# A change to a kernel

A Trainium2 kernel in raw Bass. Each change is traced through the code before it is run; then its result is given, and at the end why.

## The inputs

From the reference program:

~~~python
D_MODEL = 1024
BATCH = 1
SEQ = 1024
DEPTH = 1
CHUNK = 64
LEFT_CHUNKS = 8
BAND = (LEFT_CHUNKS + 1) * CHUNK
D_MIX = D_MODEL
D_ATTN = D_MIX // 2
D_CONV = D_MIX - D_ATTN
HEAD_DIM = 64
N_HEADS = D_ATTN // HEAD_DIM
CONV_GROUPS = 8
CONV_WIDTH = 3
MAX_REL = 128
N_REL = 2 * MAX_REL + 1
D_FF = 2816
N_SUB = 3
FFN_RES = 0.5
EPS = 1e-6
NEG_INF = -1e30
kernel_name = "hybrid_chunked_attn_shortconv_macaron_adaln"
_drawn_inputs = setup_inputs
def setup_inputs(seed: int = 0) -> dict:
    key = jax.random.key(seed)
    ks = jax.random.split(key, 24)
    f32 = jnp.float32
    D, L = D_MODEL, DEPTH
    nrm = lambda k, shape, s: jax.random.normal(k, shape, f32) * s
    return {
        "x": nrm(ks[0], (BATCH, SEQ, D), 1.0),
        "c": nrm(ks[1], (BATCH, D), 1.0),
        "w_ada": nrm(ks[2], (L, D, N_SUB * 3 * D), 0.1 * D ** -0.5),
        "b_ada": nrm(ks[3], (L, N_SUB * 3 * D), 0.01),
        "g_norm": 1.0 + nrm(ks[4], (L, N_SUB, D), 0.02),
        "w_ffn1_in": nrm(ks[5], (L, D, 2 * D_FF), D ** -0.5),
        "w_ffn1_out": nrm(ks[6], (L, D_FF, D), D_FF ** -0.5),
        "w_in": nrm(ks[7], (L, D, 3 * D_ATTN + 3 * D_CONV), D ** -0.5),
        "q_norm_g": 1.0 + nrm(ks[8], (L, HEAD_DIM), 0.02),
        "k_norm_g": 1.0 + nrm(ks[9], (L, HEAD_DIM), 0.02),
        "rel_bias": nrm(ks[10], (L, N_HEADS, N_REL), 0.2),
        "w_conv": nrm(ks[11], (L, CONV_WIDTH, D_CONV), CONV_WIDTH ** -0.5),
        "b_conv": nrm(ks[12], (L, D_CONV), 0.01),
        "g_attn_out": 1.0 + nrm(ks[13], (L, D_ATTN), 0.02),
        "g_conv_out": 1.0 + nrm(ks[14], (L, D_CONV), 0.02),
        "w_out": nrm(ks[15], (L, D_MIX, D), D_MIX ** -0.5),
        "w_ffn2_in": nrm(ks[16], (L, D, 2 * D_FF), D ** -0.5),
        "w_ffn2_out": nrm(ks[17], (L, D_FF, D), D_FF ** -0.5),
        "g_final": 1.0 + nrm(ks[18], (L, D), 0.02),
    }
def setup_inputs(seed=0):
    import zlib
    import numpy as np
    out = dict(_drawn_inputs(seed))
    spreads = {}
    factors = {'q_norm_g': 7.396,
     'k_norm_g': 6.485,
     'b_conv': 8.0,
     'g_attn_out': 105.656,
     'g_conv_out': 117.761,
     'g_final': 24.434,
     'rel_bias': 3.398,
     'w_ffn2_in': 4.925,
     'w_ffn2_out': 4.928}
    for name, (base, spread) in spreads.items():
        noise = np.random.default_rng([zlib.crc32(name.encode()), seed]).standard_normal(out[name].shape)
        drawn = base * np.exp(spread * noise) if base else spread * noise
        out[name] = __import__('jax').numpy.asarray(drawn.astype(out[name].dtype))
    for name, factor in factors.items():
        out[name] = (out[name] * factor).astype(out[name].dtype)
    return out
~~~

## The kernel

This version passes the check below. Parts that the changes do not touch are left out, as marked.

~~~python
from contextlib import ExitStack
import concourse.bass as bass
from concourse import mybir
F32 = mybir.dt.float32
F32R = mybir.dt.float32r
ALU = mybir.AluOpType
ACT = mybir.ActivationFunctionType
P = 128
D = 1024
S = 1024
FF = 2816
HALVES = 2
T = S // HALVES
TT = T // P
KD = D // P
# ... lines 16 to 18 left out
KA = DA // P
HEADS = 8
# ... lines 21 to 23 left out
NBAND = LEFT * CHUNK // P + 1
BANDW = NBAND * P
MAX_REL = 128
EPS = 1e-6
NEG = -1e30
# ... lines 29 to 32 left out
NG = KF // 2
# ... lines 34 to 68 left out
def build(nc, xT, w_ada, c_row, small, w_f1i, w_f1o, w_mix, w_mo, w_f2i, w_f2o, bias_ext, g_attn, out):
# ... lines 70 to 73 left out
    def at(name, cols, dt, off):
        top[0] = max(top[0], off + cols * 4)
        return nc.alloc_sbuf_tensor_at(name, [P, cols], dt, offset=base + off)
    KB = 1024
    x = at("x", HALVES * KD * T, F32, 0)
    R_H = 32 * KB
    h_hi = at("h_hi", KD * T, F32R, R_H)
    h_lo = at("h_lo", KD * T, F32R, R_H + 16 * KB)
# ... lines 82 to 109 left out
    rsum = tiny("rsum", 2 * HEADS)
    rrec = tiny("rrec", HEADS)
    ssum = tiny("ssum", 1)
    yvar = tiny("yvar", 1)
    yr = tiny("yr", 1)
    qg = tiny("qg", 1)
    assert base + top[0] <= nc.sbuf_usable_end, (base + top[0], nc.sbuf_usable_end)
    gbuf = [[at(f"g{half}p{par}", 2 * T, F32, (8 * par + 4 * half) * KB) for half in range(2)] for par in range(2)]
    tt = at("tt", 4 * T, F32, 16 * KB)
    s_row = at("s_row", D, F32, 24 * KB)
    ada_w = [at("ada_w0", D, F32, 28 * KB), at("ada_w1", D, F32, R_T + 6 * KB)]
    cb = at("cb", 5 * 4 * KH * P * 2, F32R, R_HID)
    gz = [at(f"gz{half}", 2 * T, F32, 128 * KB + 4 * half * KB) for half in range(2)]
    tz = at("tz", 4 * T, F32, 136 * KB)
    ga1 = at("ga1", CW, F32, 144 * KB)
    ga2 = at("ga2", CW, F32, 148 * KB)
    ua1 = at("ua1", CW, F32, 152 * KB)
    ua2 = at("ua2", CW, F32, 156 * KB)
    s_w = at("s_w", CW, F32, R_T + 10 * KB)
    s5 = at("s5", 2 * T, F32, R_T)
    ada0 = at("ada0", ADA_START * D, F32, R_HID)
    START = 3
    start_ring = at("start_ring", START * T, F32, R_HID + 68 * KB)
    s_row0 = at("s_row0", D, F32, R_T)
    a11 = at("a11", HW, F32, 64 * KB)
    a21 = at("a21", HW, F32, 86 * KB)
    a22 = at("a22", HW, F32, 108 * KB)
    a12 = at("a12", HW, F32, 130 * KB)
    hz_hi = at("hz_hi", HW, F32R, 64 * KB)
    hz_lo = at("hz_lo", HW, F32R, 86 * KB)
    out_sb = at("out_sb", KD * T, F32, R_H)
    out_sb1 = at("out_sb1", KD * T, F32, R_H + 16 * KB)
    q_sb = at("q_sb", KA * T, F32, R_HID)
    k_sb = at("k_sb", KA * S, F32, R_HID + 8 * KB)
    v_sb = at("v_sb", (S // P) * DA, F32, R_HID + 24 * KB)
    yc = at("yc", KA * T, F32, R_HID + 40 * KB)
    y_hi = at("y_hi", KD * T, F32R, R_HID + 48 * KB)
    y_lo = at("y_lo", KD * T, F32R, R_HID + 64 * KB)
    cg = at("cg", KA * T, F32, R_HID + 48 * KB)
    UW = T + 2
    u_sb = at("u_sb", KA * UW, F32, R_HID + 56 * KB)
    ytok = at("ytok", DA, F32, R_HID + 80 * KB)
# ... lines 152 to 162 stand in the diff
    with ctx:
        pair = [ctx.enter_context(nc.psum_tensor(f"pair{i}", [P, 1024], F32)) for i in range(4)]
        bank = [pair[i // 2][:, (i % 2) * 512:(i % 2 + 1) * 512] for i in range(8)]
        tpair = pair[2]
        GATE_B = (4, 5, 6, 7)
        def y_bank(qt):
            return bank[7 - qt % 2]
        def sem(name):
            return ctx.enter_context(nc.semaphore(name))
        small_in = sem("small_in")
        crow_in = sem("crow_in")
        x_in = [sem("x_in0a"), sem("x_in0b"), sem("x_in1a"), sem("x_in1b")]
        ada0_in = [sem(f"ada0_in{g}") for g in range(9)]
        ada_in = [sem("ada_in0"), sem("ada_in1")]
        ada_done = sem("ada_done")
        ga1_in = sem("ga1_in")
        ga2_in = sem("ga2_in")
        ua1_in = sem("ua1_in")
        ua2_in = sem("ua2_in")
        s1_sum = sem("s1_sum")
        s2_sum = sem("s2_sum")
        s4_sum = sem("s4_sum")
        s3_sum = sem("s3_sum")
        u1_done = sem("u1_done")
        t1_done = sem("t1_done")
        t2_done = sem("t2_done")
        t3_done = sem("t3_done")
        t4_done = sem("t4_done")
        cb_hi_done = sem("cb_hi_done")
        cb_ready = sem("cb_ready")
        s1_copy = sem("s1_copy")
        s5_copy = sem("s5_copy")
        s2_copy = sem("s2_copy")
        first_mm = sem("first_mm")
        c12_done = sem("c12_done")
        c22_done = sem("c22_done")
        c11_done = sem("c11_done")
        silu1_done = sem("silu1_done")
        silu0_done = sem("silu0_done")
        hid1_done = sem("hid1_done")
        hid0_done = sem("hid0_done")
        ht_done = sem("ht_done")
# ... lines 205 to 240 left out
        h_free = sem("h_free")
# ... lines 242 to 244 left out
        qst_mm = sem("qst_mm")
        qvar_done = sem("qvar_done")
        qpow_done = sem("qpow_done")
        qrow_done = sem("qrow_done")
        qbc_done = sem("qbc_done")
        qr_done = sem("qr_done")
        qk_done = sem("qk_done")
        cg_done = sem("cg_done")
        cv_chain = sem("cv_chain")
        yc_done = sem("yc_done")
        halo_done = sem("halo_done")
        y_tmp = sem("y_tmp")
        y_hi_done = sem("y_hi_done")
        yc_ready = sem("yc_ready")
        grow_in = sem("grow_in")
        bias_in = [sem(f"bias_in{h}") for h in range(HEADS)]
        bias_ok = sem("bias_ok")
        qrev_done = sem("qrev_done")
        s_mm = sem("s_mm")
        s_done = sem("s_done")
        p_done = sem("p_done")
        t_mm = sem("t_mm")
        pt_done = sem("pt_done")
        pv_mm = sem("pv_mm")
        rrec_done = sem("rrec_done")
        yt_done = sem("yt_done")
        ysq_done = sem("ysq_done")
        yvar_done = sem("yvar_done")
        ypow_done = sem("ypow_done")
        yn_done = sem("yn_done")
        yT_mm = sem("yT_mm")
        ya_hi_done = sem("ya_hi_done")
        ya_ready = sem("ya_ready")
        oc_mm = sem("oc_mm")
        oa_mm = sem("oa_mm")
        xc_done = sem("xc_done")
        out_done = sem("out_done")
        out_stored = sem("out_stored")
        block = ctx.enter_context(nc.Block())
        def wc(tap, ct):
            return sm[:, SM_WC + tap * KA + ct:SM_WC + tap * KA + ct + 1]
        UNITS = TT * HEADS
# ... lines 287 to 296 stand in the diff
            return TT - 1 - i if mx == 0 else i
        def key_tiles(mx, i):
            return min(NBAND, TT * mx + tile_at(mx, i) + 1)
        def spair(s):
            return pair[s % 2]
        def s_buf(mx, s, n):
            if mx == 0:
                return col(k_sb, s % 4 * S + T, n)
            return col(s_sb, s % 2 * BANDW, n)
        def p_buf(mx, s, n):
# ... lines 307 to 312 stand in the diff
            return MX[mx] + MIX_CHUNKS + (OUT_CONV.index(m) if part == 0 else KD + m) // 2
        def mod_col(sub, part, k):
            return (3 * sub + part) * KD + k
        def shift(sub, k):
            f = mod_col(sub, 0, k)
            return mod[:, f:f + 1]
        def a_scale(sub, k):
            f = mod_col(sub, 1, k)
            return mod[:, f:f + 1]
        def gate(sub, k):
            f = mod_col(sub, 2, k)
            return mod[:, f:f + 1]
        def in_chunk(F, g, c):
            return FI[F] + (G0 + GC * (g - 1) if g else 0) + c
        def in_slot(F, c):
            return (c + 3 - 3 * F) % RING
        def out_slot(F, q):
            return (q + 2 + F) % RING
        def mix_slot(n):
            return (n - MX[0]) % RING
        def raw_slot(n):
            return (n - MX[0]) % RAW
        def in_free(g, c, n):
            return n - 2 if g >= 2 and c < 3 else n - 3
        def seven(F, g):
            return (NG - 1) * F + g
        def cb_hi(b, k):
            o = b * 4 * CW + k * T
            return cb[:, o:o + T]
        def cb_lo(b, k):
            o = b * 4 * CW + 2 * CW + k * T
            return cb[:, o:o + T]
        def xt(half, k):
            return col(x, (half * KD + k) * T, T)
        def out_w(c):
            return min(2 * T, HW - 2 * T * c)
        def hid_pos(s, c):
            if s < 5:
                o = (OC * s + c) % RING * CW
                return h_hi, h_lo, o
            return hz_hi, hz_lo, c * CW
        def stored(F, g):
# ... lines 355 to 364 left out
        def _(sp):
# ... lines 366 to 368 left out
            def ada_start(i, f):
                src = w_ada[bass.ds(f, 2)].rearrange("a p c -> p a c")
# ... lines 371 to 410 left out
            def ffn_loads(F):
# ... lines 412 to 416 left out
                for g in range(1, NG - 1):
# ... lines 418 to 437 left out
                    if F == 0 and g == 1:
                        sp.wait_ge(cb_ready, CBN)
                        row = bass.AP(c_row.tensor, 0, [[0, P], [1, D]])
# ... lines 441 to 472 left out
                sp.wait_ge(hs_out, stored(F, g - 1))
                hid_load(F, 4)
                hid_last(F)
                sp.wait_ge(hs_last, 16 * (F + 1))
                hid_load(F, 5)
                sp.wait_ge(w_used, n + 7)
                down_load(F, 3, a22, OC - 1, a22_in)
                for m in range(6, OQ):
                    if m == 8:
                        hid_store(F, g)
                        sp.wait_ge(hs_out, (48 * NG - 16) * (F + 1))
                        if F == 0:
                            sp.wait_ge(ada_done, ADA_TILES)
                        x_load(F, 0, 1, 0)
                    if m == 13:
                        x_load(F, 1, 0, KH)
                    if m == 18:
                        x_load(F, 2, 0, 0)
                    if m == 25:
                        x_load(F, 3, 1, KH)
                    hid_load(F, m)
                    c = m - OC - 2
                    if 0 <= c < OC:
                        down_load(F, 2, a12, c, a12_in)
                    c = m - 3 * OC - 2
                    if 0 <= c < OC:
                        sp.wait_ge(os4_sum, OC * F + c + 1)
                        sp.wait_ge(w_ready, FO[F] + 2 * OC + c + 1)
                        down_load(F, 3, a22, c, a22_in)
                    c = m - 3 * OC - 3
                    if 0 <= c < OC:
                        sp.wait_ge(w_ready, FO[F] + 3 * OC + c + 1)
                        down_load(F, 2, a12, c, a12_in)
            def mix_load(n, w, i):
                L = n - MX[0]
                if L < RAW:
                    sp.wait_ge(hid_ready, OQ - RAW + L + 1)
                else:
                    sp.wait_ge(w_ready, n - RAW + 1)
                src = w[bass.ds(i, 1)].rearrange("a p c -> (a p) c")
                sp.dma_start(col(raw, raw_slot(n) * CW, CW), src).then_inc(raw_in[raw_slot(n)], 16)
            def mix_loads(mx):
                b = MX[mx]
# ... lines 516 to 536 stand in the diff
            sp.dma_start(sm[:], small).then_inc(small_in, 16)
            row = bass.AP(c_row.tensor, 0, [[0, P], [1, D]])
            sp.dma_start(s_row0[:], row).then_inc(crow_in, 16)
            def x_start(i):
                a = i % 2 * KH * T
                sp.dma_start(col(x, i * KH * T, KH * T), xT[i // 2, :, a:a + KH * T]).then_inc(x_in[i], 16)
            x_start(0)
            x_start(1)
            ada_start(0, mod_col(0, 1, 0))
            ada_start(1, mod_col(0, 1, 2))
            ada_start(2, mod_col(0, 0, 0))
            ada_start(3, mod_col(0, 0, 2))
            group_load(0, 0, 0, ga1, ga1_in)
            group_load(0, 0, 2, ua1, ua1_in)
            x_start(2)
            x_start(3)
            ada_start(4, mod_col(0, 1, KH))
            ada_start(5, mod_col(0, 1, KH + 2))
            group_load(0, 0, 1, ga2, ga2_in)
            ada_start(6, mod_col(0, 0, KH))
            ada_start(7, mod_col(0, 0, KH + 2))
            group_load(0, 0, 3, ua2, ua2_in)
            sp.dma_start(col(ada0, ada_place(16) * D, D), w_ada[mod_col(0, 2, 0)]).then_inc(ada0_in[8], 16)
            ffn_loads(0)
            mix_loads(0)
            mix_loads(1)
            sp.wait_ge(ya_ready, 2 * TT)
            group_load(1, 0, 0, ga1, ga1_in)
            group_load(1, 0, 1, ga2, ga2_in)
            sp.wait_ge(w_ready, MX[1] + 31)
            group_load(1, 0, 2, ua1, ua1_in)
            sp.wait_ge(w_ready, MX[1] + 32)
            group_load(1, 0, 3, ua2, ua2_in)
            ffn_loads(1)
        @block.gpsimd
        def _(pool):
            nc.gpsimd.memset(ident[:], 0.0).then_inc(const_done, 1)
            nc.gpsimd.memset(mhalf[:], -0.5).then_inc(const_done, 1)
            nc.gpsimd.memset(one2[:], 1.0).then_inc(const_done, 1)
            pool.wait_ge(const_done, 3)
            nc.gpsimd.affine_select(out=ident[:], in_=ident[:], compare_op=ALU.not_equal, fill=1.0, base=0,
                                    pattern=[[-1, P]], channel_multiplier=1).then_inc(const_done, 1)
# ... lines 579 to 613 left out
                lo, hi = slice(0, T), slice(T, 2 * T)
                pool.wait_ge(hid1_done, G + 1)
                pool.wait_ge(hid0_done, CREDIT + G + 1)
                if g == 1:
                    pool.wait_ge(cb_ready, CBN * F + 20)
                if g > 1:
                    pool.wait_ge(hs_out, stored(F, g - 1))
                nc.gpsimd.tensor_tensor(t[:, 0:T], g0[:, lo], g1[:, lo], ALU.subtract).then_inc(ht_done, 1)
                nc.gpsimd.tensor_tensor(t[:, 2 * T:3 * T], g0[:, hi], g0[:, lo], ALU.subtract).then_inc(ht_done, 1)
                pool.wait_ge(ht_done, 4 * G + 1)
                nc.gpsimd.tensor_tensor(t[:, T:2 * T], g0[:, hi], t[:, 0:T], ALU.subtract).then_inc(ht_done, 1)
                pool.wait_ge(ht_done, 4 * G + 3)
                nc.gpsimd.tensor_tensor(t[:, 3 * T:4 * T], g1[:, hi], t[:, T:2 * T], ALU.subtract).then_inc(ht_done, 1)
            def groups(F):
                for g in range(1, NG):
                    sum_s1(F, g)
                    sum_s2(F, g)
                    sum_s4(F, g)
                    sum_s3(F, g)
                    hid_blocks(F, g - 1)
                hid_blocks(F, NG - 1)
            power(0)
            power(1)
            groups(0)
            power(NORM_OF_OUT[0][0])
            for mx in range(2):
                b, inn = MX[mx], MIX_CHUNKS
                nrm = NORM_IN_MIX[mx]
                power(nrm)
                for u in range(8):
                    g = 8 * mx + u
                    pool.wait_ge(qvar_done, g + 1)
                    pool.wait_ge(qbc_done, g) if g else None
                    pool.wait_ge(bc_done, nrm + 1) if u == 0 else None
                    nc.gpsimd.tensor_tensor(rinv[:], var[:], mhalf[:], ALU.pow).then_inc(qpow_done, 1)
                    pool.wait_ge(qpow_done, g + 1)
                    wide = bass.AP(rinv[:].tensor, rinv[:].offset, [list(rinv[:].ap[0]), [1, 2 * TT], [0, HD]])
                    nc.gpsimd.tensor_copy(qrow[:].rearrange("p (r d) -> p r d", d=HD), wide).then_inc(qrow_done, 1)
                def reverse_q(qt):
                    if qt == 0:
                        pool.wait_ge(qk_done, 8 * (mx + 1))
                    if qt >= 2:
# ... lines 656 to 674 stand in the diff
                    pool.wait_ge(w_hi_done, n + 1)
                    sl, rs = mix_slot(n) * CW, raw_slot(n) * CW
                    nc.gpsimd.tensor_tensor(col(w_lo, sl, CW), col(raw, rs, CW), col(w_hi, sl, CW).bitcast(F32),
                                            ALU.subtract).then_inc(w_ready, 1)
                def y_power(qt):
                    pool.wait_ge(yvar_done, TT * mx + qt + 1)
                    nc.gpsimd.tensor_tensor(yr[:], yvar[:], mhalf[:, 0:1], ALU.pow).then_inc(ypow_done, 1)
                out_lo(0)
                out_lo(1)
                power(NORM_CONV[mx])
                out_lo(2)
                out_lo(3)
# ... lines 687 to 699 stand in the diff
                    pool.wait_ge(sq_done, norm_sq(n) + 1 + m)
                    pool.wait_ge(acc_done, norm_acc(n) + 1 + m)
                    nc.gpsimd.tensor_tensor(acc[:], acc[:], sq[:], ALU.add).then_inc(acc_done, 1)
            power(7)
            groups(1)
            power(8)
            power(9)
        @block.scalar
        def _(act):
            def in_hi(F, g, c):
                G, n = NG * F + g, in_chunk(F, g, c)
                kind = (KINDS if g else FIRST_KINDS[F])[c]
                if kind == "A11":
                    act.wait_ge(ga1_in, 16 * (G + 1))
                    src = ga1
                elif kind == "A12":
                    act.wait_ge(ga2_in, 16 * (G + 1))
                    src = ga2
                elif kind == "A21":
                    act.wait_ge(ua1_in, 16 * (G + 1))
                    src = ua1
                elif kind == "A22":
                    act.wait_ge(ua2_in, 16 * (G + 1))
                    src = ua2
                elif kind == "S1":
                    act.wait_ge(s1_sum, seven(F, g))
                    src = s_w
                elif kind == "S2":
                    act.wait_ge(s2_sum, seven(F, g))
                    src = s_w
                elif kind == "S4":
                    act.wait_ge(s4_sum, seven(F, g))
                    src = s_w
                else:
                    act.wait_ge(s3_sum, seven(F, g))
                    src = ga1
                if n >= RING:
                    act.wait_ge(w_used, in_free(g, c, n))
                nc.scalar.copy(col(w_hi, in_slot(F, c) * CW, CW), src[:]).then_inc(w_hi_done, 1)
            def out_hi(F, q):
                s, c = q // OC, q % OC
                n = FO[F] + q
# ... lines 742 to 796 left out
            def h_part(inst, m, sub):
                act.wait_ge(h_tmp, KD * inst + m + 1)
                nc.scalar.activation(col(h_hi, m * T, T), tmp[:], ACT.Identity, bias=shift(sub, m)).then_inc(h_hi_done, 1)
# ... lines 800 to 803 left out
            def first_part(m):
                act.wait_ge(h_tmp, m + 1)
                nc.scalar.activation(col(h_hi, m * T, T), xt(0, m), ACT.Identity, bias=shift(0, m)).then_inc(h_hi_done, 1)
# ... lines 807 to 814 left out
            def block_hi(F, k):
                act.wait_ge(u1_done, KD * F + k + 1)
                dst = cb_hi(B12, k) if k < KH else cb_hi(B22, k - KH)
                nc.scalar.activation(dst, xt(1, k), ACT.Identity, bias=shift(2 * F, k)).then_inc(cb_hi_done, 1)
# ... lines 819 to 864 left out
            def groups(F):
                for g in range(1, NG):
                    last = g == NG - 1
# ... lines 868 to 882 left out
                    if last:
# ... lines 884 to 894 left out
                    if last:
# ... lines 896 to 964 left out
            for mx in range(2):
# ... lines 966 to 1003 left out
                def softmax(s):
                    qt, h = s // HEADS, s % HEADS
                    nb = key_tiles(mx, qt)
# ... lines 1007 to 1010 left out
                    sl = s_buf(mx, s, nb * P)
                    r = (qt % 2) * HEADS + h
                    nc.scalar.activation(sl, sl, ACT.Exp, scale=-1.0, bias=nmax[:, s % 4:s % 4 + 1],
# ... lines 1014 to 1019 left out
                def y_split(qt):
# ... lines 1021 to 1023 left out
                    src = bass.AP(yb[:].tensor, yb[:].offset + P - 1, [list(yb[:].ap[0]), [P, KA], [-1, P]])
# ... lines 1025 to 1029 left out
                for s in range(UNITS):
# ... lines 1031 to 1034 left out
                    if s in OUT_SPLITS[mx]:
                        mix_hi(b + MIX_CHUNKS + OUT_SPLITS[mx][s])
                    if s == CONV_SPREAD[mx]:
                        spread(NORM_CONV[mx], col(rstd, mx * T, T))
                    if s in CONV_SPLIT[mx]:
                        conv_part(CONV_SPLIT[mx].index(s))
                    if s % HEADS == 2 and s > HEADS:
                        y_square(s // HEADS - 1)
                    if s % HEADS == 6 and s > HEADS:
                        y_split(s // HEADS - 1)
# ... lines 1045 to 1048 left out
                if mx == 1:
                    for m in range(KH):
                        mix_hi(b + MIX_CHUNKS + KH + m)
                        act.wait_ge(h_tmp, KD * 3 + m + 1)
                        nc.scalar.activation(col(h_hi, m * T, T), xt(0, m), ACT.Identity, bias=shift(2, m))\
                            .then_inc(h_hi_done, 1)
                for m in range(KD):
                    if mx == 0:
                        h_part(2, m, 1)
                    elif m < KH:
                        k = KH + m
                        act.wait_ge(h_tmp, KD * 3 + k + 1)
                        nc.scalar.activation(col(h_hi, k * T, T), xt(0, k), ACT.Identity, bias=shift(2, k))\
# ... lines 1062 to 1087 left out
        def _(dve):
# ... lines 1089 to 1098 left out
            def out_lo(F, q):
                s, c = q // OC, q % OC
                kind = STEP_KINDS[s]
                src = {"A11": a11, "S3": a11, "S1": a22, "S2": a22, "A22": a22}.get(kind, a12)
                a, w, o = 2 * T * c, out_w(c), out_slot(F, q) * CW
                dve.wait_ge(w_hi_done, FO[F] + q + 1)
                nc.vector.tensor_tensor(col(w_lo, o, w), col(src, a, w), col(w_hi, o, w).bitcast(F32),
                                        ALU.subtract).then_inc(w_ready, 1)
# ... lines 1107 to 1275 left out
            def groups(F):
                for g in range(1, NG):
                    last = g == NG - 1
                    slots = ada_slots(g) if F == 0 else ()
                    t = ada_before(g)
                    for c in range(GC):
# ... lines 1282 to 1293 left out
                        elif not last:
                            in_lo(F, g + 1, c - 5)
                        elif c == 5:
                            out_lo(F, 0)
                            hid_lo(F, 0)
                        else:
                            out_lo(F, 1)
                            hid_lo(F, 1)
                            out_lo(F, 2)
# ... lines 1303 to 1348 left out
            def down(F):
                n0, n1 = NORM_OF_OUT[F]
                for q in range(OQ):
                    s, c = q // OC, q % OC
                    if q + 3 < OQ:
                        out_lo(F, q + 3)
# ... lines 1355 to 1452 left out
            for mx in range(2):
# ... lines 1454 to 1491 left out
                    cgt = col(cg, ct * T, T)
                    cv = 4 * (KA * mx + ct)
                    if c >= 4:
                        if mx == 0:
                            nc.vector.memset(ug[:, 0:2], 0.0).then_inc(halo_done, 1)
                        else:
                            nc.vector.tensor_copy(ug[:, 0:2], halo[:, 2 * ct:2 * ct + 2]).then_inc(halo_done, 1)
                        dve.wait_ge(cg_done, KA * mx + ct + 1)
                        dve.wait_ge(w_used, b + MIX_CONV + c + 1)
                        nc.vector.tensor_tensor(ug[:, 2:UW], bank[ct][:], cgt, ALU.mult).then_inc(cv_chain, 1)
                        dve.wait_ge(halo_done, 2 * KA + ct + 1 if mx else 2 * ct + 1)
                        if mx == 0:
                            dve.wait_ge(cv_chain, cv + 1)
                            nc.vector.tensor_copy(halo[:, 2 * ct:2 * ct + 2], ug[:, T:UW]).then_inc(halo_done, 1)
                        dve.wait_ge(cv_chain, cv + 1)
                        nc.vector.tensor_scalar(cgt, ug[:, 2:UW], wc(2, ct), sm[:, SM_BC + ct:SM_BC + ct + 1],
                                                ALU.mult, ALU.add).then_inc(cv_chain, 1)
                        for tap in (1, 0):
                            dve.wait_ge(cv_chain, cv + 3 - tap)
                            nc.vector.scalar_tensor_tensor(cgt, ug[:, tap:tap + T], wc(tap, ct), cgt,
                                                           ALU.mult, ALU.add).then_inc(cv_chain, 1)
                def conv_gate(ct):
                    dve.wait_ge(w_used, b + MIX_CONV + 8 + ct + 1)
                    dve.wait_ge(cv_chain, 4 * (KA * mx + ct) + 4)
                    nc.vector.tensor_tensor(col(yc, ct * T, T), bank[GATE_B[ct]][:], col(cg, ct * T, T), ALU.mult)\
                        .then_inc(yc_done, 1)
                def conv_first(ct):
                    g = KA * mx + ct
                    dve.wait_ge(rstd_done, NORM_CONV[mx] + 1) if ct == 0 else None
                    dve.wait_ge(yc_ready, g) if g else None
                    nc.vector.scalar_tensor_tensor(tmp[:], col(yc, ct * T, T), sm[:, SM_GC + ct:SM_GC + ct + 1],
                                                   col(rstd, mx * T, T), ALU.mult, ALU.mult).then_inc(y_tmp, 1)
                def conv_second(ct):
                    dve.wait_ge(y_hi_done, KA * mx + ct + 1)
                    yl = (KA + ct) * T
                    nc.vector.tensor_tensor(col(y_lo, yl, T), tmp[:], col(y_hi, yl, T).bitcast(F32),
                                            ALU.subtract).then_inc(yc_ready, 1)
                def scores(s):
                    qt, h = s // HEADS, s % HEADS
                    nb = key_tiles(mx, qt)
                    g = UNITS * mx + s
                    dve.wait_ge(s_mm, g + 1)
# ... lines 1534 to 1545 stand in the diff
                    qt = s // HEADS
                    nb = key_tiles(mx, qt)
                    g = UNITS * mx + s
                    dve.wait_ge(t_mm, g + 1)
                    if s >= AHEAD[mx]:
                        dve.wait_ge(pv_mm, g - AHEAD[mx] + 1)
                    nc.vector.tensor_copy(p_buf(mx, s, nb * P), t_buf(mx, s, nb * P)).then_inc(pt_done, 1)
                def y_rows(qt):
                    n = TT * mx + qt
                    dve.wait_ge(pv_mm, UNITS * mx + HEADS * (qt + 1))
                    r = (qt % 2) * HEADS
                    if n:
                        dve.wait_ge(yt_done, n)
                    nc.vector.reciprocal(rrec[:], rsum[:, r:r + HEADS]).then_inc(rrec_done, 1)
                    dve.wait_ge(rrec_done, n + 1)
                    if n:
                        dve.wait_ge(yT_mm, n)
                    rb = bass.AP(rrec[:].tensor, rrec[:].offset, [list(rrec[:].ap[0]), [1, HEADS], [0, HD]])
                    nc.vector.tensor_tensor(ytok[:].rearrange("p (h d) -> p h d", h=HEADS),
                                            y_bank(qt)[:].rearrange("p (h d) -> p h d", h=HEADS), rb,
                                            ALU.mult).then_inc(yt_done, 1)
                def y_norm(qt):
                    n = TT * mx + qt
                    dve.wait_ge(ysq_done, n + 1)
                    if n:
                        dve.wait_ge(ypow_done, n)
                    nc.vector.tensor_scalar(yvar[:], ssum[:], 1.0 / DA, EPS, ALU.mult, ALU.add).then_inc(yvar_done, 1)
                def y_norm2(qt):
                    n = TT * mx + qt
                    dve.wait_ge(ypow_done, n + 1)
                    dve.wait_ge(grow_in, 16)
                    nc.vector.scalar_tensor_tensor(ytok[:], ytok[:], yr[:, 0:1], g_row[:], ALU.mult, ALU.mult)\
                        .then_inc(yn_done, 1)
                def y_low(qt):
                    n = TT * mx + qt
                    dve.wait_ge(ya_hi_done, n + 1)
                    yb = y_bank(qt)
                    src = bass.AP(yb[:].tensor, yb[:].offset + P - 1, [list(yb[:].ap[0]), [P, KA], [-1, P]])
                    c = tile_at(mx, qt) * P
                    sl = slice(c, c + P)
                    hi = y_hi[:, 0:KA * T].rearrange("p (t c) -> p t c", t=KA)[:, :, sl]
                    lo = y_lo[:, 0:KA * T].rearrange("p (t c) -> p t c", t=KA)[:, :, sl]
# ... lines 1588 to 1608 left out
                for s in range(UNITS):
# ... lines 1610 to 1616 left out
                    if s - 1 in CONV_SPLIT[mx]:
                        conv_second(CONV_SPLIT[mx].index(s - 1))
                    if s in CONV_SPLIT[mx]:
                        conv_first(CONV_SPLIT[mx].index(s))
                    if mx == 0 and s - 1 in OUT_FILL:
                        x_conv(OUT_FILL.index(s - 1))
                    if s > HEADS:
                        qt = s // HEADS - 1
                        if s % HEADS == 1:
                            y_rows(qt)
                        if s % HEADS == 3:
                            y_norm(qt)
                        if s % HEADS == 4:
                            y_norm2(qt)
                        if s % HEADS == 6:
# ... lines 1632 to 1676 left out
        def _(pe):
            def passes(dst, lh, ll, rh, rl, first, last):
                nc.tensor.matmul(dst, lh, rh, start=first, stop=False)
                nc.tensor.matmul(dst, lh, rl, start=False, stop=False)
                return nc.tensor.matmul(dst, ll, rh, start=False, stop=last)
# ... lines 1682 to 1702 left out
            def norm_spread(n):
                pe.wait_ge(pow_done, n + 1)
                for t in range(TT):
                    r = rinv[:, t:t + 1]
                    src = bass.AP(r.tensor, r.offset, [list(r.ap[0]), [0, P]])
# ... lines 1708 to 1869 left out
            def mixer(mx):
# ... lines 1871 to 1903 left out
                        mm = nc.tensor.transpose(bank[5][:, t * P:(t + 1) * P], qrow[:, t * P:(t + 1) * P], ident[:])
                    mm.then_inc(qbc_done, 1)
                pe.wait_ge(xu_done, 28) if mx == 0 else pe.wait_ge(x_done, CREDIT + KD)
                for u in range(8):
                    if u >= 4:
                        pe.wait_ge(qk_done, 8 * mx + u - 3)
                    projection(b + MIX_QK + u, u % 4)
                    if u == 0:
                        pe.wait_ge(v_done, TT * (mx + 1))
                        norm_stats(nrm)
                    if u == 1:
                        norm_spread(nrm)
                    if u >= 1:
                        qk_stats(u - 1)
                    if u >= 2:
                        qk_spread(u - 2)
                for c in range(8):
                    if c < 4:
                        pe.wait_ge(qk_done, 8 * mx + 5 + c)
                    else:
                        pe.wait_ge(cg_done, KA * mx + c - 3)
                    projection(b + MIX_CONV + c, c % 4)
                    if c == 0:
                        qk_stats(7)
                        qk_spread(6)
                    if c == 1:
                        qk_spread(7)
                def score_pair(s):
                    qt = s // HEADS
                    g = UNITS * mx + s
                    qg_ = TT * mx + qt
                    nb = key_tiles(mx, qt)
                    keys_end = TT * mx + tile_at(mx, qt) + 1
                    if s % HEADS == 0:
                        pe.wait_ge(qrev_done, qg_ + 1)
                    if s >= 2:
                        pe.wait_ge(s_done, g)
                    else:
                        pe.wait_ge(cv_chain, 4 * (KA * mx + KA - 1) + 1)
                    hp = (s % HEADS) // 2
                    c0 = hp * S + (keys_end - nb) * P
                    for a in range(0, nb * P, 512):
# ... lines 1946 to 1952 stand in the diff
                def prob_mm(s):
                    qt = s // HEADS
                    g = UNITS * mx + s
                    nb = key_tiles(mx, qt)
                    pe.wait_ge(p_done, g + 1)
                    if mx == 0:
                        pe.wait_ge(pt_done, s - 1) if s >= 2 else pe.wait_ge(yc_done, s + 1)
                    else:
                        pe.wait_ge(pt_done, g) if s else pe.wait_ge(yc_done, KA + 2)
                    for a in range(nb):
                        mm = nc.tensor.transpose(t_buf(mx, s, nb * P)[:, a * P:(a + 1) * P],
                                                 s_buf(mx, s, nb * P)[:, a * P:(a + 1) * P], ident[:])
                    mm.then_inc(t_mm, 1)
                def value_mm(s):
                    qt, h = s // HEADS, s % HEADS
                    qg_ = TT * mx + qt
                    g = UNITS * mx + s
                    nb = key_tiles(mx, qt)
                    keys_end = TT * mx + tile_at(mx, qt) + 1
                    pe.wait_ge(pt_done, g + 1)
                    if s == 0:
                        pe.wait_ge(yc_done, KA * (mx + 1))
                    if h == 0 and qt >= 2:
                        pe.wait_ge(ya_ready, qg_ - 1)
                    if h == 0 and qt == 1 and mx == 1:
                        pe.wait_ge(rstd_done, NORM_CONV[mx] + 1)
                    for a in range(nb):
                        kt = keys_end - nb + a
                        mm = nc.tensor.matmul(y_bank(qt)[:, h * HD:(h + 1) * HD],
                                              p_buf(mx, s, nb * P)[:, a * P:(a + 1) * P],
                                              v_sb[:, kt * DA + h * HD:kt * DA + (h + 1) * HD],
                                              start=(a == 0), stop=(a == nb - 1))
                    mm.then_inc(pv_mm, 1)
                def y_turn(qt):
                    n = TT * mx + qt
                    pe.wait_ge(yn_done, n + 1)
                    for t in range(KA):
                        mm = nc.tensor.transpose(y_bank(qt)[:, t * P:(t + 1) * P], ytok[:, t * P:(t + 1) * P], ident[:])
                    mm.then_inc(yT_mm, 1)
                pe.wait_ge(qvar_done, 8 * (mx + 1))
                pe.wait_ge(qr_done, 8 * (mx + 1))
                pe.wait_ge(rstd_done, nrm + 1)
                for k in range(KD):
# ... lines 1996 to 2006 left out
                    if k < KD - 1:
                        mm.then_inc(h_free, 1)
                def out_part(m, part, bk, first, last):
# ... lines 2010 to 2012 left out
                    for e in range(KA):
                        k = (KA, 0)[part] + e
                        mm = passes(bank[bk][:], *w_block(mix_slot(n), KA * (m % 2) + e), *act_tile(y_hi, y_lo, k),
                                    first and e == 0, last and e == KA - 1)
                    mm.then_inc(w_used if m % 2 else (oc_mm, oa_mm)[part], 1)
                for s in range(UNITS):
# ... lines 2019 to 2023 left out
                    if mx == 0 and s in OUT_FILL:
                        i = OUT_FILL.index(s)
# ... lines 2026 to 2032 left out
                    if s % HEADS == 5 and s > HEADS:
                        y_turn(s // HEADS - 1)
# ... lines 2035 to 2074 left out
def kernel(**inputs):
# ... lines 2076 to 2100 left out
    arrays = {
# ... lines 2102 to 2110 left out
        "bias_ext": np.pad(g["rel_bias"][0][:, :2 * MAX_REL], ((0, 0), (BANDW + P - 1 - 2 * MAX_REL, 0)), mode="edge"),
# ... lines 2112 to 2123 left out
~~~

## The check

Each version is built for the chip and then run in the instruction-level simulator with its race detector on. The run must end, and the outputs must be finite and agree with the reference within bounds. A version can fail by a data race, a semaphore race, a deadlock, NaN or inf, wrong values, a read of memory that it has not written, or a refusal by the build. The simulator fills memory that was never written with NaN and refuses most reads of bytes that still belong to an earlier tile.

## Change 1, to the kernel above

~~~diff
--- before.py
+++ after.py
@@ -152,11 +152,12 @@
     g_row = at("g_row", DA, F32, R_HID + 82 * KB)
     halo = at("halo", KA * 2, F32, R_HID + 84 * KB)
     q_rev1 = at("q_rev1", KA * P, F32, R_HID + 84 * KB + 64)
-    bias = at("bias", HEADS * BANDW, F32, R_H)
+    bias = at("bias", 2 * KD * T, F32, R_H)
     s_sb = at("s_sb", 2 * BANDW, F32, R_H + 20 * KB)
     pT = at("pT", 2 * BANDW, F32, R_H + 25 * KB)
     q_rev0 = at("q_rev0", KA * P, F32, R_H + 30 * KB)
-    q_rev = [q_rev1, q_rev0]
+    q_revh = at("q_revh", KA * P, F32, R_H + 24 * KB)
+    q_rev = [[q_rev1, q_revh], [q_rev1, q_rev0]]
     def col(t, start, n):
         return t[:, bass.ds(start, n)]
     ctx = ExitStack()
@@ -287,10 +288,10 @@
         AHEAD = (4, 2)
         H_EARLY, H_LATE = 5, 7
         CONV_STATS, CONV_SPREAD = (5, 6), (7, 8)
-        CONV_SPLIT = [(8, 9, 10, 11), (15, 18, 23, 26)]
-        OUT_SPLITS = [{0: 0, 1: 1, 4: 2, 6: 3, 15: 4, 19: 5, 23: 6}, {1: 0, 2: 1, 7: 2, 10: 3}]
+        CONV_SPLIT = [(8, 10, 12, 14), (15, 18, 23, 26)]
+        OUT_SPLITS = [{0: 0, 1: 1, 4: 2, 6: 3, 19: 4, 23: 5, 28: 6}, {1: 0, 2: 1, 7: 2, 10: 3}]
         OUT_CONV = (2, 3, 4, 5, 6, 7, 0, 1)
-        OUT_FILL = (12, 14, 16, 18, 20, 22)
+        OUT_FILL = (16, 18, 20, 22, 24, 27)
         FILL_BANK = (1, 3)
         OUT_BANK = [(1, 3, 0, 2, 1, 3, 0, 2), (7, 6, 4, 5, 0, 1, 2, 3)]
         def tile_at(mx, i):
@@ -307,6 +308,12 @@
             if mx == 0:
                 return col(v_sb, (TT + s % 4) * DA, n)
             return col(pT, s % 2 * BANDW, n)
+        def bias_at(mx, h):
+            return ((h % 2) * KD + h // 2) * T if mx == 0 else h * BANDW
+        def bias_cols(mx):
+            return T if mx == 0 else BANDW
+        def bias_count(mx, n):
+            return HEADS + 2 * n if mx else n
         def t_buf(mx, s, n):
             return bank[4 + s % 2][:, 0:n] if mx == 0 else tpair[:, 0:n]
         def out_chunk(mx, m, part):
@@ -516,21 +523,20 @@
                 for i in range(MIX_CHUNKS):
                     mix_load(b + i, w_mix, i)
                 def bias_load(h):
-                    last = min(((h + 1) * BANDW - 1) // T, KD - 1)
+                    n = bias_cols(mx)
+                    last = h // 2 if mx == 0 else min(((h + 1) * BANDW - 1) // T, KD - 1)
                     if last < KD - 1:
                         sp.wait_ge(h_free, (KD - 1) * mx + last + 1)
                     else:
                         sp.wait_ge(w_used, b + MIX_CONV + 12)
-                    src = bass.AP(bias_ext.tensor, h * (BANDW + P - 1), [[1, P], [1, BANDW]])
-                    sp.dma_start(col(bias, h * BANDW, BANDW), src).then_inc(bias_in[h], 16)
+                    src = bass.AP(bias_ext.tensor, h * (BANDW + P - 1) + BANDW - n, [[1, P], [1, n]])
+                    sp.dma_start(col(bias, bias_at(mx, h), n), src).then_inc(bias_in[h], 16)
                 if mx == 0:
                     g0 = bass.AP(g_attn.tensor, 0, [[0, P], [1, DA]])
                     sp.dma_start(g_row[:], g0).then_inc(grow_in, 16)
-                for h in range(5):
-                    bias_load(h)
                 for m in range(RAW):
                     mix_load(b + MIX_CHUNKS + m, w_mo, m)
-                for h in range(5, HEADS):
+                for h in range(HEADS):
                     bias_load(h)
                 for m in range(RAW, KD):
                     mix_load(b + MIX_CHUNKS + m, w_mo, m)
@@ -656,19 +662,23 @@
                         pool.wait_ge(s_mm, UNITS * mx + HEADS * (qt - 1))
                     src = bass.AP(q_sb[:].tensor, q_sb[:].offset + tile_at(mx, qt) * P + P - 1,
                                   [list(q_sb[:].ap[0]), [T, KA], [-1, P]])
-                    nc.gpsimd.tensor_copy(q_rev[qt % 2][:].rearrange("p (t c) -> p t c", t=KA), src)\
+                    nc.gpsimd.tensor_copy(q_rev[mx][qt % 2][:].rearrange("p (t c) -> p t c", t=KA), src)\
                         .then_inc(qrev_done, 1)
                 reverse_q(0)
                 for h in range(HEADS):
                     pool.wait_ge(bias_in[h], 16 * (mx + 1))
                     if h:
-                        pool.wait_ge(bias_ok, 2 * (HEADS * mx + h))
+                        pool.wait_ge(bias_ok, bias_count(mx, h))
                     else:
                         pool.wait_ge(qrev_done, TT * mx + 1)
-                    nc.gpsimd.memset(bias[64:128, h * BANDW + BANDW - 64:h * BANDW + BANDW], NEG).then_inc(bias_ok, 1)
-                    pool.wait_ge(bias_ok, 2 * (HEADS * mx + h) + 1)
-                    nc.gpsimd.memset(bias[0:64, h * BANDW:h * BANDW + 64], NEG).then_inc(bias_ok, 1)
-                pool.wait_ge(bias_ok, 2 * HEADS * (mx + 1))
+                    o, n = bias_at(mx, h), bias_cols(mx)
+                    nc.gpsimd.memset(bias[64:128, o + n - 64:o + n], NEG).then_inc(bias_ok, 1)
+                    if mx == 1:
+                        pool.wait_ge(bias_ok, bias_count(mx, h) + 1)
+                        nc.gpsimd.memset(bias[0:64, o:o + 64], NEG).then_inc(bias_ok, 1)
+                pool.wait_ge(bias_ok, bias_count(mx, HEADS))
+                if mx == 0:
+                    pool.wait_ge(h_free, 5)
                 reverse_q(1)
                 def out_lo(m):
                     n = b + inn + m
@@ -687,13 +697,13 @@
                 reverse_q(2)
                 y_power(0)
                 reverse_q(3)
+                y_power(1)
                 if mx == 0:
                     out_lo(4)
-                y_power(1)
+                    out_lo(5)
+                y_power(2)
                 if mx == 0:
-                    out_lo(5)
                     out_lo(6)
-                y_power(2)
                 y_power(3)
                 for m in range(KD):
                     n = NORM_OF_MIX[mx]
@@ -1534,12 +1544,12 @@
                     if s >= AHEAD[mx]:
                         dve.wait_ge(t_mm, g - AHEAD[mx] + 1)
                     if qt == 0:
-                        dve.wait_ge(bias_ok, 2 * (HEADS * mx + h + 1))
+                        dve.wait_ge(bias_ok, bias_count(mx, h + 1))
                     if s == 0:
                         dve.wait_ge(h_free, (KD - 1) * mx + H_EARLY)
                     nc.vector.tensor_tensor_reduce(
                         out=s_buf(mx, s, nb * P), in0=spair(s)[:, 0:nb * P],
-                        in1=bias[:, (h + 1) * BANDW - nb * P:(h + 1) * BANDW],
+                        in1=col(bias, bias_at(mx, h) + bias_cols(mx) - nb * P, nb * P),
                         scale=-1.0, scalar=3e38, op0=ALU.add, op1=ALU.min,
                         accum_out=nmax[:, s % 4:s % 4 + 1]).then_inc(s_done, 1)
                 def probs(s):
@@ -1946,7 +1956,7 @@
                         w = min(512, nb * P - a)
                         for e in range(2):
                             rows = slice(e * HD, (e + 1) * HD)
-                            mm = nc.tensor.matmul(spair(s + e)[:, a:a + w], q_rev[qt % 2][rows, hp * P:(hp + 1) * P],
+                            mm = nc.tensor.matmul(spair(s + e)[:, a:a + w], q_rev[mx][qt % 2][rows, hp * P:(hp + 1) * P],
                                                   k_sb[rows, c0 + a:c0 + a + w], start=True, stop=True)
                             if a + w == nb * P:
                                 mm.then_inc(s_mm, 1)
~~~

### Trace

1. Diff, in order.
- `bias` grows to 2*8*512 columns, 32 KB at R_H. `q_revh` is new at R_H+24 KB (2 KB), and `q_rev` is now indexed [mx][parity].
- mx=0 schedule tables move: CONV_SPLIT to 8,10,12,14; OUT_SPLITS chunks 4,5,6 to 19,23,28; OUT_FILL to 16,18,20,22,24,27.
- New helpers `bias_at`, `bias_cols`, `bias_count`.
- `bias_load` gets a new width, source, destination and `h_free` wait. The RAW output-weight loads now precede all bias loads, in both mixers.
- Pool: `q_rev[mx]`, one bias memset in mx 0 against two in mx 1, an added `h_free` 5 wait, and a reordered `y_power`/`out_lo` sequence.
- DVE `scores`: new `bias_ok` count and bias slice. PE `score_pair`: `q_rev[mx]`.

2. Space. T=512, KD=8, BANDW=640. `bias` covers bytes 0..32 KB of R_H, exactly h_hi and h_lo (16 KB each). In mx 0, `((h % 2) * KD + h // 2) * T` gives h0 col 0, h1 col 4096, h2 col 512, h6 col 1536, h7 col 5632. Even heads fill 0..8 KB and odd heads 16..24 KB. `q_revh` takes 24..26 KB, directly after h7 and inside the declared bias tensor, but no mx 0 bias access reaches it. `s_sb` (20..25 KB) and `pT` (25..30 KB) are used only where mx is 1. There, bias ends at 8*640*4 = 20 KB. No live overlap.

3. Does a bias DMA overwrite an h tile still being read? Head h lands in tile h//2 of h_hi or h_lo. The wait is `h_free` ≥ h//2+1: 1 for h 0 and 1, 4 for h 6 and 7. PE raises `h_free` once per k<7 in the closing projection, on a matmul, and matmuls complete in program order. The matmuls of that loop are left out; the printed increment `mm.then_inc(h_free, 1)` is per tile k. Tile h//2 is released. In mx 1 the old rule stands: h0 last=1, h4 last=6, h5..7 wait on `w_used`.

4. Is `q_revh` written too early? 24 KB is h_lo + 8 KB, tile 4. `pool.wait_ge(h_free, 5)` follows k=4. That closes it. In mx 1, `q_rev0` at 30 KB is tile 7, and pool passes `bias_in[5..7]`, whose DMAs waited on the whole projection, before `reverse_q(1)`. That remains true.

5. Reuse of `q_revh`: `reverse_q(3)` waits `s_mm` ≥ 8*2 = 16, so all eight qt=1 score heads have read it. `reverse_q(2)` waits 8 for q_rev1. PE picks `q_rev[mx][qt % 2]`, the same table as the writer, after `qrev_done` ≥ qg_+1.

6. Bias values. Formerly band column j on partition p held ext[h*767+p+j]. Now n=512 starts 128 later, so local c holds j=c+128. `scores` takes the last nb*128 of 512, and mx 0 has nb = 4,3,2,1 (`tile_at` 3,2,1,0), so nb never reaches 5 and the width never exceeds 512. The right-hand mask stays on the last 64 columns. The dropped mask covered j 0..63, read only with nb=5. Largest index for h=7: 7*767+128+127+511 = 6135, the last element of 8*767 = 6136. In bounds and equal.

7. `bias_ok` arithmetic. mx 0: one increment per head, waits h, total 8; DVE waits h+1. mx 1: the first memset gives 9, and the wait is `bias_count(1,0)+1` = 9; the second gives 10. DVE waits 8+2(h+1), 10 for h0; the end is 24. For a middle head, h=3 waits 14, increments to 15, waits 15, reaches 16. All increments come from pool and each is waited before the next, apart from the first of mx 1, whose predecessor was waited as 8. No double meaning.

8. Did anything lean on the removed mx 0 wait `w_used` b+MIX_CONV+12, which reached DVE through bias? `scores` in mx 0 writes k_sb's second half, not h, and reads `spair` after `s_mm`, which PE issues after the projection. `t_buf` banks 4,5 wait `yc_done` s+1 for s<2, and `value_mm(0)` waits all four. Those guards are independent of bias.

9. Load order as a deadlock? Out chunk m<RAW waits `w_ready` ≤ b+MIX_CHUNKS, i.e. input chunks only. The last projection needs those chunks anyway, and no printed bias consumer precedes them. Chunks m≥RAW wait on pool `out_lo`, which runs after bias (in mixer 1 the last two wait also on DVE's `mix_lo`); SP already issued the bias loads. No cycle in printed lines.

10. Ring order in mx 0. RING is left out; `hid_pos` placing modulo RING*CW inside h_hi suggests 4. Fill i uses chunk i//2, so chunks 0,1,2 are released at PE 18, 22, 27. ACT splits 4,5,6 at 19, 23, 28. Each follows by one step, the same distance as before (14/15, 18/19, 22/23).

11. Pool tail in mx 0: y_power(1), needed by `y_norm2` at DVE 20, has yvar from DVE 19. Then out_lo(4) (ACT 19), out_lo(5) (ACT 23), y_power(2) (yvar at DVE 27, needed at 28), out_lo(6) (ACT 28), y_power(3). Had out_lo(6) stayed ahead of y_power(2), it would sit behind ACT 28 with DVE 28 waiting; the new order avoids that.

12. Convolution norm: DVE firsts at 8,10,12,14, seconds at 9,11,13,15. `conv_first` waits `yc_ready` g, so `tmp` is free; `conv_second` waits `y_hi_done`. At 14 ACT does `conv_part(3)` then `y_split(0)`; DVE issues `conv_first(3)` before its step-14 `y_low`. No loop. The last `yc_ready` comes at DVE 15, ahead of the first fill at PE 16. `y_square`'s scratch is not printed, but it already shared step 10 with a conv part.

13. Do the fill banks collide with scores? FILL_BANK is (1,3). mx 0 scores have width ≤512, so they touch only banks 0 and 2; transposes use 4,5 and values 6,7. Late fills stay clear. The odd step 27 depends on chunk 2 and earlier drains only; x_conv(5) falls at DVE 28, inside 32 units.

14. Later h writes over `q_revh`: DVE took `s_mm` after PE's reads. Ordered, though the h_lo writer is left out.

15. Weighing. No fault was found. The riskiest new access is the pool write to `q_revh` over h_lo tile 4, closed by `pool.wait_ge(h_free, 5)`. Residual risk lies in unprinted loop bodies around the moved steps. The forecast is that the version passes.

Verdict before the run: it passes the check (chance of passing: 85 in 100).

### Result

The version passed the check.

## Why change 1 passed

A near version failed with a data race:

~~~text
RaceCondition: Single-core race (core 0)
READ(h_lo_51) without proper synchronization with prior op WRITE(q_rev0_120) which is Pool instruction #125, but this READ is only synchronized with Pool instructions through #118.
Prior Instruction I-1301 :  PL TensorCopy wait:S[bias_ok]>=8 out=[dt.float32@q_rev0_120_set:[[512, 128], [1, 512]]] in=[dt.float32@q_sb_105_set+383:[[2048, 128], [512, 4], [-1, 128]]]  update:S[qrev_done]++1
[cut]
~~~

From that version to this one:

~~~diff
--- before.py
+++ after.py
@@ -157,5 +157,6 @@
     pT = at("pT", 2 * BANDW, F32, R_H + 25 * KB)
     q_rev0 = at("q_rev0", KA * P, F32, R_H + 30 * KB)
-    q_rev = [q_rev1, q_rev0]
+    q_revh = at("q_revh", KA * P, F32, R_H + 24 * KB)
+    q_rev = [[q_rev1, q_revh], [q_rev1, q_rev0]]
     def col(t, start, n):
         return t[:, bass.ds(start, n)]
@@ -662,5 +663,5 @@
                     src = bass.AP(q_sb[:].tensor, q_sb[:].offset + tile_at(mx, qt) * P + P - 1,
                                   [list(q_sb[:].ap[0]), [T, KA], [-1, P]])
-                    nc.gpsimd.tensor_copy(q_rev[qt % 2][:].rearrange("p (t c) -> p t c", t=KA), src)\
+                    nc.gpsimd.tensor_copy(q_rev[mx][qt % 2][:].rearrange("p (t c) -> p t c", t=KA), src)\
                         .then_inc(qrev_done, 1)
                 reverse_q(0)
@@ -677,4 +678,6 @@
                         nc.gpsimd.memset(bias[0:64, o:o + 64], NEG).then_inc(bias_ok, 1)
                 pool.wait_ge(bias_ok, bias_count(mx, HEADS))
+                if mx == 0:
+                    pool.wait_ge(h_free, 5)
                 reverse_q(1)
                 def out_lo(m):
@@ -1954,5 +1957,5 @@
                         for e in range(2):
                             rows = slice(e * HD, (e + 1) * HD)
-                            mm = nc.tensor.matmul(spair(s + e)[:, a:a + w], q_rev[qt % 2][rows, hp * P:(hp + 1) * P],
+                            mm = nc.tensor.matmul(spair(s + e)[:, a:a + w], q_rev[mx][qt % 2][rows, hp * P:(hp + 1) * P],
                                                   k_sb[rows, c0 + a:c0 + a + w], start=True, stop=True)
                             if a + w == nb * P:
~~~

The riskiest spot is the Pool copy in `reverse_q(1)`, whose destination lies in `h_lo` while PE is still running the closing mixer-0 projection.

In the near version `q_rev[qt % 2]` picked `q_rev0` at `R_H + 30 * KB`. That is 14 KB into `h_lo`, so it is tile 7, the last one PE reads. The copy waited only for `bias_ok` to reach 8. The narrower mixer-0 bias loads wait for `h_free` of at most 4, so that count no longer implies a finished projection. The message names exactly this: `WRITE(q_rev0_120)` with `wait:S[bias_ok]>=8`, against a `READ(h_lo_51)`.

Before change 1, heads 5 to 7 waited `sp.wait_ge(w_used, b + MIX_CONV + 12)`. Their bias DMAs and memsets carried that order to the copy.

This version writes `q_revh` at 24 KB, which is 8 KB into `h_lo`, tile 4. `pool.wait_ge(h_free, 5)` holds the copy until PE has counted tiles 0 to 4. The increment sits on a matmul, and the Trainium skill's TensorE page states that matmuls complete in program order. Mixer 1 keeps `q_rev0`, where its last bias loads still wait on `w_used`. The deciding rule, that an overwrite of a tile that another engine reads, with no barrier between them, needs a completion wait covering the tile's reads, is the race detector's message applied to the code.

On a chip. No chip run of this version is shown, and a pass in the simulator leaves that open.

The trace in hindsight. The forecast was right. Step 4 decided it: tile 4 of `h_lo` against `pool.wait_ge(h_free, 5)`, with the mixer-1 order checked separately. Recounted and found to agree: the bias placement, the last index 6135 of 6136 elements, and the `bias_ok` counts 8, 9, 10 and 24. Step 8 looked for what else leaned on the removed `w_used` wait but did not list `reverse_q`; step 4 had covered it. Its words "which PE issues after the projection" rest on left-out lines, and the printed wait of `scores(0)` on `h_free` with `H_EARLY = 5` suggests that the first scores may be issued inside that projection. The same reliance on left-out lines holds for other steps, as do the loop body in step 3, the ring size in step 10 and the `h_lo` writer in step 14. The pass settles, for the simulator, the doubts about load order and the moved steps.

To carry over. When a load's wait is weakened because its data became smaller, list every later write that was ordered only through that load. For each one placed over a buffer still being read, check that the count it waits for covers the exact tile it overwrites.
